# A change to a kernel

A Trainium2 kernel in raw Bass. Each change is traced through the code before it is run; then its result is given, and at the end why.

## The inputs

From the reference program:

~~~python
D_MODEL = 2048
BATCH = 1
SEQ = 512
DEPTH = 1
CHUNK = 64
N_PREV_CHUNKS = 8
BAND = N_PREV_CHUNKS + 1
REL_CLIP = 128
A_HEADS = 8
A_HEAD_DIM = 128
A_WIDTH = A_HEADS * A_HEAD_DIM
LRU_WIDTH = 512
LRU_BLOCKS = 8
LRU_BLOCK_DIM = LRU_WIDTH // LRU_BLOCKS
CONV_WIDTH = 4
LRU_C = 8.0
N_MEM = 256
C_HEADS = 4
C_HEAD_DIM = 128
C_WIDTH = C_HEADS * C_HEAD_DIM
MIX_WIDTH = A_WIDTH + LRU_WIDTH + C_WIDTH
IN_WIDTH = 3 * A_WIDTH + 2 * LRU_WIDTH + C_WIDTH
N_BRANCHES = 3
PEER_HEADS = 8
N_KEYS = 128
N_EXPERTS = N_KEYS * N_KEYS
PEER_QDIM = 256
PEER_HALF = PEER_QDIM // 2
PEER_TOPK = 16
TOK_BLOCK = 128
EPS = 1e-6
NEG = -1e30
kernel_name = "hybrid_chunk_attn_rglru_memxattn_peer"
~~~

The reference program's inputs, by name, type and shape:

~~~text
x: float32 [1, 512, 2048]
mem: float32 [1, 256, 2048]
norm1_g: float32 [2048]
w_in: float32 [2048, 4608]
attn_q_norm_g: float32 [128]
attn_k_norm_g: float32 [128]
rel_bias: float32 [8, 257]
conv_w: float32 [4, 512]
conv_b: float32 [512]
lru_wa: float32 [8, 64, 64]
lru_ba: float32 [512]
lru_wx: float32 [8, 64, 64]
lru_bx: float32 [512]
lru_lambda: float32 [512]
mem_norm_g: float32 [2048]
w_mem_kv: float32 [2048, 1024]
xq_norm_g: float32 [128]
xk_norm_g: float32 [128]
w_gate: float32 [2048, 6144]
b_gate: float32 [6144]
w_branch: float32 [2048, 2048]
w_o: float32 [2048, 2048]
norm2_g: float32 [2048]
w_peer_q: float32 [2048, 2048]
peer_keys: float32 [8, 2, 128, 128]
peer_u: float32 [16384, 2048]
peer_v: float32 [16384, 2048]
~~~

## The kernel

This version passes the check below. Parts that the changes do not touch are left out, as marked.

~~~python
from contextlib import ExitStack
import concourse.bass as bass
import numpy as np
from concourse import mybir
F32 = mybir.dt.float32
U32 = mybir.dt.uint32
F32R = mybir.dt.float32r
ALU = mybir.AluOpType
ACT = mybir.ActivationFunctionType
AX_X = mybir.AxisListType.X
P = 128
D = 2048
KC = D // P
S = 512
TT = S // P
MEM = 256
MT = MEM // P
CHUNK = 64
HA = 8
HC = 4
DH = 128
LC = 4
TAPS = 4
# ... lines 24 to 31 left out
NX = 16
# ... lines 33 to 46 left out
SLOTS = 4
# ... lines 48 to 59 left out
S_QC = T_QC - T_LRU
# ... lines 61 to 71 left out
W_PIECES, G_PIECES = 6, 4
# ... lines 73 to 77 left out
N_FIRST = sum(FIRST_ROWS)
N_DOT, N_ADD = 2 * JG + len(MORE_DOT), 2 * JG + len(MORE_ADD)
N_LOOP = 5
G_TURN, T_LAST, N_TURN = 6, 5, 10
# ... lines 82 to 90 left out
    before, behind, n = [[] for _ in range(NH)], [[] for _ in range(NH)], 2
# ... lines 92 to 101 left out
def parts_split(n, half=1):
    return n + 1 if isinstance(n, int) and n < R_V else 2 * n - R_V + half + 1
class Steps:
    def __init__(self, eng, sem):
        self.eng, self.sem, self.start, self.n, self.turn, self.per = eng, sem, 0, 0, None, 0
    def loop(self, turn, per, first=0):
        self.start, self.n, self.turn, self.per = self.start + self.n - first * per, 0, turn, per
# ... lines 109 to 111 left out
    def did(self, ins):
        ins.then_inc(self.sem, 1)
        self.n += 1
        return self.n
    def wait(self, n=None):
        n = self.start + (self.n if n is None else n)
        self.eng.wait_ge(self.sem, n if self.turn is None else self.turn * self.per + n)
def hybrid_block(nc, x_t, mem_t, g1, g2, gmem, head_g, w_memk, w_memv, w_qk, w_lru_in, w_v, rel_rev,
                 lru_w, lru_vec, w_mix, b_gate, w_o, w_pq, keys, w_exp, u_rows, v_rows, out_t):
    ctx = ExitStack()
    with ctx:
        def sb(name, shape, dt=F32):
            return ctx.enter_context(nc.sbuf_tensor(name, shape, dt))
        def sem(name):
            return ctx.enter_context(nc.semaphore(name))
        ones = sb("ones", [P, P])
        ident = sb("ident", [P, P])
        iota = sb("iota", [P, P])
        vecs = sb("vecs", [P, 3 * KC])
        hgain = sb("hgain", [P, 4])
        bgate = sb("bgate", [P, 3 * KC])
# ... lines 133 to 138 stand in the diff
        ssum = sb("ssum", [P, 2, TT])
        rinv = sb("rinv", [P, 2, TT])
        QM, KV, QC, GL, XL = 0, 4096, 12288, 14336, 16384
        MK, MV, TZ, Z = 18448, 19472, 20496, 22544
# ... lines 143 to 147 left out
        ring = [place(f"ring{i}", 64 + 8 * i, [16, P]) for i in range(SLOTS)]
# ... lines 149 to 156 left out
        w_hi = [place(f"w_hi{i}", 80 + 16 * i, [16, P], F32R) for i in range(2)]
        w_lo = [place(f"w_lo{i}", 88 + 16 * i, [16, P], F32R) for i in range(2)]
# ... lines 159 to 202 left out
        msq = at(QC, KC, MEM)
# ... lines 204 to 208 left out
        xl = at(XL, LC, S + TAPS - 1)
        mk = at(MK, HC, MEM)
        mv = at(MV, MT, HC * DH)
        rt = [at(Z + 1024 * i, S) for i in range(2)]
        sq = [at(Z + 1024 * i + 512, S) for i in range(2)]
        lw = at(TZ, 2, LC, P)
# ... lines 215 to 233 left out
        sumsq = at(Z, S)
        sqx = at(Z + 512, S)
        rt2 = at(Z + 1024, S)
        h2 = [at(Z + 1536 + 512 * i, S) for i in range(2)]
# ... lines 238 to 255 left out
        bank = [ctx.enter_context(nc.psum_tensor(f"bank{i}", [P, S], F32)) for i in range(8)]
        t_ps = [bank[4][:, :], bank[5][:, 0:3 * P], bank[6][:, 0:2 * P], bank[5][:, 3 * P:]]
        band_ps = [bank[0][:, 3 * P:], bank[2][:, 0:2 * P], bank[0][:, 0:3 * P], bank[1][:, :]]
        cross_ps = [bank[0][:, 0:MEM], bank[1][:, 0:MEM], bank[2][:, 0:MEM], bank[2][:, MEM:]]
# ... lines 260 to 262 left out
        x_dram = nc.dram_tensor("x_tokens", [NX, D], F32).ap()
# ... lines 264 to 267 left out
        const_made = sem("const_made")
        mem_sq, x_sq = sem("mem_sq"), sem("x_sq")
        mem_acc, x_acc = sem("mem_acc"), sem("x_acc")
        norm_ss = sem("norm_ss")
        norm_rt = sem("norm_rt")
        mem_h, h_ready = sem("mem_h"), sem("h_ready")
# ... lines 274 to 276 left out
        part_used = sem("part_used")
        branch_high, branch_ready = sem("branch_high"), sem("branch_ready")
        x_back, m_hi_ok, m_ready = sem("x_back"), sem("m_hi_ok"), sem("m_ready")
# ... lines 280 to 287 stand in the diff
        rel_in, rel_filled, rel_out, bias_in, bias_ok = (
            sem("rel_in"), sem("rel_filled"), sem("rel_out"), sem("bias_in"), sem("bias_ok"))
        class Attention:
# ... lines 291 to 306 left out
        x2_ok, x2_sq, x2_sum = sem("x2_ok"), sem("x2_sq"), sem("x2_sum")
        h2_ready = sem("h2_ready")
        h2_made, h2_hi = sem("h2_made"), sem("h2_hi")
# ... lines 310 to 315 stand in the diff
            sem("g_shift"), sem("g_exp"), sem("route_ok"), sem("route_tr"), sem("route_copied"))
        ident_ok, tok_mm, tok_copied = sem("ident_ok"), sem("tok_mm"), sem("tok_copied")
        acc_zero, gath_col, gath_free, gath_gelu, gath_act = (
# ... lines 319 to 334 left out
        def cross_s(e, q):
            return s_sb[e][:, MEM * q:MEM * (q + 1)]
# ... lines 337 to 342 left out
        def _(sync):
            def load(tile, src):
                if tile >= SLOTS:
                    sync.wait_ge(tile_done, tile - SLOTS + 1)
                slot = ring[tile % SLOTS][:, :, :].rearrange("p a b -> p (a b)")
# ... lines 348 to 353 left out
            for q in range(4):
                sync.dma_start(xT[:, 4 * q:4 * q + 4, :], x_t[:, 4 * q:4 * q + 4, :]).then_inc(x_in[q], 16)
            for k in range(1, HC):
# ... lines 357 to 362 stand in the diff
                sync.wait_ge(tile_done, T_MV + k + 1)
                load_half(k, w_lru_in[k])
            def load_pairs(w, split, first, turns):
                with sync.Fori(0, turns) as t:
                    for k in range(2):
                        sync.wait_ge(quarter_lo, 8 * t + 4 * (split + k + 1))
                        load_half(k, row(w, 2 * t + first + k))
# ... lines 370 to 382 left out
            def load_raw(m, src):
                sync.wait_ge(split_lo, m - 1)
                sync.dma_start(ring[m_slot][:, :, :].rearrange("p a b -> p (a b)"), src).then_inc(raw_in[m_slot], 16)
            for m_slot in range(2):
                sync.wait_ge(quarter_lo, 4 * (S_WO + KC - 1 + m_slot))
                sync.dma_start(ring[m_slot][:, :, :].rearrange("p a b -> p (a b)"), w_pq[m_slot]).then_inc(raw_in[m_slot], 16)
            def load_tile(n, src, slot, number=None):
                sync.wait_ge(split_lo, n - 1 if number is None else number)
                sync.dma_start(ring[slot][:, :, :].rearrange("p a b -> p (a b)"), src).then_inc(raw_in[slot], 16)
# ... lines 392 to 448 left out
            def load_gelus(g, a, pieces=range(G_PIECES)):
                tiles = JG // G_PIECES
                for p in pieces:
                    sync.dma_start(act_in[a][:, tiles * p:tiles * (p + 1), 0:ND],
                                   gel_dram[bass.ds(JG * g + tiles * p, tiles)].rearrange("j p n -> p j n")).then_inc(act_raw[a], 16)
# ... lines 454 to 503 left out
        def _(pool):
            nc.gpsimd.memset(ident[:, :], 0.0).then_inc(pool_step, 1)
            pool.iota(iota[:, :], [[1, P]], base=0, channel_multiplier=0,
                      allow_small_or_imprecise_dtypes=True).then_inc(const_made, 1)
# ... lines 508 to 515 stand in the diff
                    pool.wait_ge(quarter_hi, 4 * number + q + 1)
                    nc.gpsimd.tensor_tensor(p_lo[:, part, :], ring[slot][:, part, :], p_hi[:, part, :].bitcast(F32),
                                            ALU.subtract).then_inc(quarter_lo, 1)
            pool.wait_ge(tile_done, T_LRU)
# ... lines 520 to 528 left out
            def v_stage(h):
                if h < HA:
                    nc.gpsimd.tensor_copy(vs[h % 2], vA[:, :, h * DH:(h + 1) * DH]).then_inc(at_a.staged_v, 1)
                else:
                    j = h - HA
                    nc.gpsimd.tensor_copy(vs[h % 2][:, 0:MT, :], mv[:, :, j * DH:(j + 1) * DH]).then_inc(at_c.staged_v, 1)
            def fill_low(i):
                number, q = S_QC + 1 + i // 4, i % 4
                part = slice(4 * q, 4 * q + 4)
                pool.wait_ge(quarter_hi, 4 * number + q + 1)
                nc.gpsimd.tensor_tensor(p_lo[:, part, :], ring[number % 2][:, part, :], p_hi[:, part, :].bitcast(F32),
                                        ALU.subtract).then_inc(quarter_lo, 1)
# ... lines 541 to 547 left out
            pool.wait_ge(v_copied, MT + 2 * TT)
# ... lines 549 to 576 left out
            nc.gpsimd.memset(sumsq, 0.0).then_inc(x2_sum, 1)
            def add_square(c):
# ... lines 579 to 583 left out
                nc.gpsimd.tensor_tensor(sumsq, sumsq, sqx, ALU.add).then_inc(x2_sum, 1)
# ... lines 585 to 587 left out
                    add_square(2 * t + k)
            low_part(1, S_WO + KC - 1)
            add_square(KC - 2)
            def low(n, b):
# ... lines 592 to 597 stand in the diff
                for b in range(2):
                    low(2 * t + b, b)
            low(R_DVE - 1, (R_DVE - 1) % 2)
            pool.wait_ge(x_ready, 2)
            for k in range(NS):
                part, of = slice(NX * k, NX * k + NX), slice(NX * k, NX * k + NX)
                pool.dma_start(x_idx[part, :], x_of[P - NX:, of]).then_inc(x_put, 16)
                pool.dma_start(x_w[part, :], x_wof[P - NX:, of]).then_inc(x_put, 16)
            def column(index, i, b):
                nc.gpsimd.tensor_copy(g_col[b][:, :], index[:, bass.ds(i, 1), :].rearrange("p a h -> p (a h)")).then_inc(gath_col, 1)
            def gather(first, rows, index, t, following=None):
                for b in range(4):
                    pool.wait_ge(gath_col, 4 * t + b + 1 + first)
                    for half in range(2):
                        to = 2 * (b % 2) + half
                        pool.wait_ge(gath_free, 8 * t + 2 * b + half + 1 + 2 * first)
# ... lines 614 to 620 left out
            def gather_all(first, rows, index, count, following, begin=0):
                with pool.Fori(begin, count // 4 - 1) as t:
                    gather(first, rows, index, t)
                gather(first, rows, index, count // 4 - 1, following)
# ... lines 625 to 642 left out
        def _(act_e):
            def f(out, in_, func=ACT.Copy, **kw):
                return nc.scalar.activation(out, in_, func, **kw)
            for dst, src in ((vecs[:, 0:KC], g1), (vecs[:, KC:2 * KC], g2), (vecs[:, 2 * KC:], gmem),
# ... lines 647 to 663 stand in the diff
            def head_root(n, width, number):
                act_e.wait_ge(head_ss, number)
                f(rt[n % 2][:, 0:width], bank[4 + n % 2][:, 0:width], ACT.Sqrt, scale=1.0 / DH,
                  bias=eps[:, 0:1]).then_inc(head_rt, 1)
            for k in range(HC):
                act_e.wait_ge(tile_done, T_MK + k + 1)
                f(mk[:, k, :], bank[k][:, 0:MEM]).then_inc(acc_copied, 1)
                if k >= 2:
                    act_e.wait_ge(head_ss, k - 1)
                f(sq[k % 2][:, 0:MEM], bank[k][:, 0:MEM], ACT.Square).then_inc(head_sq, 1)
                if k >= 2:
                    act_e.wait_ge(head_ok, k - 1)
                if k == 0:
# ... lines 677 to 683 stand in the diff
                            rext[:, :].unsqueeze(1).to_broadcast([HA, P, EXT])).then_inc(rel_out, 16)
            for c in range(KC):
                act_e.wait_ge(h_made, c + 1)
                f(norm_hi[:, c, :], hT[:, c, :]).then_inc(h_high, 1)
            def high_part(slot, number, tiles, used, quarters=range(4)):
                act_e.wait_ge(pair_in[slot], 16 * tiles)
                for q in quarters:
                    if q < 3:
                        act_e.wait_ge(part_used, 3 * number + q - 2)
                    else:
                        act_e.wait_ge(tile_done, used)
                    part = slice(4 * q, 4 * q + 4)
                    f(p_hi[:, part, :], ring[slot][:, part, :]).then_inc(quarter_hi, 1)
            act_e.wait_ge(tile_done, T_MV + 3)
            act_e.wait_ge(pair_in[0], 16)
            for q in range(4):
                f(p_hi[:, 4 * q:4 * q + 4, :], ring[0][:, 4 * q:4 * q + 4, :]).then_inc(quarter_hi, 1)
            act_e.wait_ge(tile_done, T_MV + 4)
            for m in range(MT):
                f(mv[:, m, :], bank[2 + m][:, :]).then_inc(v_copied, 1)
            high_part(1, 1, 1, T_LRU + 1)
            act_e.wait_ge(vec_in, 16 * 6)
            act_e.wait_ge(lam_abs, 1)
# ... lines 707 to 713 stand in the diff
                two_ahead(T_LRU + k)
            act_e.wait_ge(h_ready, KC)
            def gate_pair(p):
                side = p // 2
                for k in (2 * (p % 2), 2 * (p % 2) + 1):
                    act_e.wait_ge(lru_mm, LC * side + k + 1)
                    if side and k == 0:
                        act_e.wait_ge(conv_ok, LC)
                    f((rg, ig)[side][:, k, :], bank[6 + k % 2][:, :], ACT.Sigmoid, bias=lvec[:, 5 + side, k:k + 1]
                      ).then_inc(lru_sig, 1)
                if side == 0:
                    act_e.wait_ge(sp_ok, 1)
                    for k in (2 * p, 2 * p + 1):
                        act_e.wait_ge(lru_sig, k + 1)
                        f(rg[:, k, :], rg[:, k, :], ACT.Tanh, scale=sp[:, 5, k:k + 1]).then_inc(lru_tanh, 1)
            for t in range(N_QK // 4):
                for k in range(4):
# ... lines 731 to 740 left out
                    if t == 2:
                        act_e.wait_ge(lru_m2, k + 1)
                        f(rg[:, k, :], rg[:, k, :], ACT.Sqrt).then_inc(lru_mult, 1)
# ... lines 744 to 767 left out
            def copies(h):
# ... lines 769 to 776 left out
                else:
                    for kt in range(MT):
                        act_e.wait_ge(at_c.turned, MT * (h - HA) + (MT if kt else 1))
                        f(pTc[kt], bank[4 + kt][:, :]).then_inc(at_c.probsT, 1)
            def fill_high(i):
                number, k = S_QC + 1 + i // 4, i // 4
# ... lines 783 to 793 left out
                if i % 4 == 2 and 1 <= k <= HC:
                    act_e.wait_ge(qc_ss, k)
                    f(fill_sq[(k - 1) % 2][:, :], fill_ps[(k - 1) % 2], ACT.Sqrt, scale=1.0 / DH,
                      bias=eps[:, 0:1]).then_inc(qc_rt, 1)
# ... lines 798 to 811 left out
            def chunk_gates(c):
                for b in range(3):
# ... lines 814 to 817 left out
                    f(sig[:, b, :], bank[b][:, :], ACT.Sigmoid, bias=bgate[:, bass.ds(KC * b + c, 1)]
# ... lines 819 to 831 left out
            merged_high(KC - 1)
            with act_e.Fori(0, KC // 2 - 1) as t:
                for k in range(2):
# ... lines 835 to 847 stand in the diff
            act_e.wait_ge(keys_in, 16)
            def high_ahead(n, b):
                act_e.wait_ge(raw_in[b], n * 8 + (32 - 8 * b))
                f(w_hi[b][:, :, :], ring[b][:, :, :]).then_inc(split_hi, 1)
            def gelu(e, n, b, first=False):
                act_e.wait_ge(tile_done, n + T_PQ + 1)
                if not first:
# ... lines 855 to 865 left out
            def third_high(q):
                part = slice(4 * q, 4 * q + 4)
                f(w_hi[0][:, part, :], ring[0][:, part, :]).then_inc(third_hi if q < 3 else split_hi, 1)
# ... lines 869 to 930 left out
            def high_half(n, b, half):
                part = slice(half * (KC // 2), (half + 1) * (KC // 2))
                f(w_hi[b][:, part, :], ring[b][:, part, :]).then_inc(split_hi, 1)
# ... lines 934 to 970 left out
        def _(dve):
            v = nc.vector
            st = Steps(dve, dve_step)
            def step(ins):
                st.did(ins)
                st.wait()
            v.memset(ones[:, :], 1.0).then_inc(const_made, 1)
            v.memset(eps[:, :], EPS).then_inc(const_made, 1)
            for q in range(1, 4):
                dve.wait_ge(mem_sq, q + 1)
                if q > 1:
# ... lines 982 to 993 stand in the diff
            v.scalar_tensor_tensor(out=sp[:, 0, :], in0=lam, scalar=-1.0, in1=lam, op0=ALU.mult, op1=ALU.max).then_inc(lam_abs, 1)
            def head_norm(n, dst, width, gain, number):
                dve.wait_ge(head_rt, number)
                r = rt[n % 2][:, 0:width]
                st.did(v.reciprocal(r, r))
                st.wait()
                v.scalar_tensor_tensor(out=dst, in0=dst, scalar=gain, in1=r, op0=ALU.mult, op1=ALU.mult
# ... lines 1001 to 1006 left out
            for k in range(HC):
                head_norm(k, mk[:, k, :], MEM, hgain[:, 3:4], k + 1)
                if k == 1:
                    dve.wait_ge(norm_rt, 2)
                    step(v.reciprocal(rtx, rtx))
            for c in range(KC + 1):
# ... lines 1013 to 1015 left out
                if c:
                    dve.wait_ge(h_high, c)
                    v.tensor_tensor(norm_lo[:, c - 1, :], hT[:, c - 1, :], norm_hi[:, c - 1, :].bitcast(F32),
                                    ALU.subtract).then_inc(h_ready, 1)
            dve.wait_ge(lam_exp, 1)
            y, z, z2, s4 = sp[:, 1, :], sp[:, 2, :], sp[:, 3, :], sp[:, 4, :]
            step(v.tensor_scalar(z, y, 2.0, None, ALU.add))
            step(v.reciprocal(z, z))
            step(v.tensor_tensor(z, z, y, ALU.mult))
# ... lines 1025 to 1073 left out
            def shift(e, q, row, scale, done):
                step(v.reduce_max(smax[:, e, q:q + 1], row, AX_X))
                v.tensor_scalar(nmax[:, e, q:q + 1], smax[:, e, q:q + 1], scale, None, ALU.mult).then_inc(done, 1)
            def take(h):
# ... lines 1078 to 1085 left out
                for i, q in enumerate(ORDER):
# ... lines 1087 to 1095 left out
                    if near:
                        st.wait()
                    dve.wait_ge(at_a.taken, TT * h + i + 1)
                    shift(e, q, row, -1.0, at_a.shifted)
            def scale(h):
# ... lines 1101 to 1136 left out
            for k in range(KC):
# ... lines 1138 to 1141 left out
                v.tensor_tensor(branch_lo[k], branches[k], branch_hi[k].bitcast(F32), ALU.subtract).then_inc(branch_ready, 1)
            def merge(c):
# ... lines 1144 to 1148 left out
                st.did(v.tensor_tensor(sig[:, 0, :], sig[:, 0, :], sig[:, 1, :], ALU.add))
                st.wait()
                v.tensor_tensor(merged[:, bass.ds(c, 1), :].rearrange("p a s -> p (a s)"), sig[:, 0, :], sig[:, 2, :],
                                ALU.add).then_inc(merged_ok, 1)
            def merged_low(c):
                dve.wait_ge(m_hi_ok, c + 1)
                v.tensor_tensor(h_lo[:, c, :], merged[:, c, :], h_hi[:, c, :].bitcast(F32), ALU.subtract
                                ).then_inc(m_ready, 1)
            with dve.Fori(0, KC - 1) as c:
                st.loop(c, 1)
                merge(c)
                st.end(KC - 1)
# ... lines 1161 to 1172 left out
            for k in range(4):
                if k == 3:
                    dve.wait_ge(split_hi, 1)
                    v.tensor_tensor(w_lo[1][:, :, :], ring[0][:, :, :], w_hi[1][:, :, :].bitcast(F32), ALU.subtract
                                    ).then_inc(split_lo, 1)
# ... lines 1178 to 1194 stand in the diff
                                    ).then_inc(h2_ready, 1)
            dve.wait_ge(const_made, 4)
            for q in range(4):
                part = slice(4 * q, 4 * q + 4)
                if q < 3:
                    dve.wait_ge(third_hi, q + 1)
                else:
                    dve.wait_ge(split_hi, 3)
                v.tensor_tensor(w_lo[0][:, part, :], ring[0][:, part, :], w_hi[0][:, part, :].bitcast(F32), ALU.subtract
                                ).then_inc(third_lo if q < 3 else split_lo, 1)
            v.tensor_copy(ident_r[:, :], ident[:, :]).then_inc(ident_ok, 1)
            dve.sem_inc(sc_free, 4)
            def best16(groups):
                def pause():
                    st.wait()
                    dve.sem_inc(wait_held, 1)
                dve.sem_inc(wait_held, 1)
                for half in (slice(0, 8), slice(8, 16)):
                    for s, val, idx in groups:
                        st.did(v.max(val[:, half], s))
                    pause()
                    for s, val, idx in groups:
                        st.did(v.max_index(idx[:, half], val[:, half], s))
                    pause()
                    if half.start == 0:
                        for s, val, idx in groups:
                            st.did(v.match_replace(s, val[:, half], s, LOWEST))
                        pause()
            with dve.Fori(0, PH // 2) as t:
                st.loop(t, 2 * (15 * TT + 10))
                for e in range(2):
# ... lines 1226 to 1241 left out
                    st.wait()
# ... lines 1243 to 1245 left out
                    st.wait()
                    for side in range(2):
                        dst = route[:, side, :, bass.ds(2 * t + e, 1), :].rearrange("p m a k -> p m (a k)")
                        st.did(v.reduce_sum(dst, pick[:, side, :, :].rearrange("p (m k) n -> p m k n", m=TT), AX_X))
                    st.wait()
# ... lines 1251 to 1253 left out
            v.tensor_tensor(gv, gv, gmx.unsqueeze(2).to_broadcast([P, TT * PH, TOPK]), ALU.subtract).then_inc(g_shift, 1)
# ... lines 1255 to 1271 left out
            v.reduce_sum(x_sel[:, :], ident[:, :].rearrange("p (s t) -> p t s", s=NS), AX_X).then_inc(x_ready, 1)
            dve.wait_ge(tok_mm, 1)
            dve.wait_ge(route_copied, 3)
            def low(b, number):
                dve.wait_ge(split_hi, number)
                v.tensor_tensor(w_lo[b][:, :, :], ring[b][:, :, :], w_hi[b][:, :, :].bitcast(F32), ALU.subtract
                                ).then_inc(split_lo, 1)
            dve.wait_ge(split_lo, R_DVE)
# ... lines 1280 to 1309 left out
            def low_half(b, n, half):
                part = slice(half * (KC // 2), (half + 1) * (KC // 2))
                dve.wait_ge(split_hi, parts_split(n, half))
                v.tensor_tensor(w_lo[b][:, part, :], ring[b][:, part, :], w_hi[b][:, part, :].bitcast(F32), ALU.subtract
                                ).then_inc(split_lo, 1)
            def weigh(g, a, j):
# ... lines 1316 to 1323 left out
                v.tensor_tensor(act_lo[a][:, j, 0:ND], raw, act_hi[a][:, j, 0:ND].bitcast(F32), ALU.subtract).then_inc(act_ok, 1)
# ... lines 1325 to 1391 left out
            def turn(g, q):
                if q < T_LAST:
                    first = N_FIRST + N_DOT * G_TURN
# ... lines 1395 to 1420 left out
            done = 0
            for n in range(R_TAB + NTB + 1, R_V + 2):
# ... lines 1423 to 1427 left out
                for i in range(done, done + FIRST_ROWS[n - R_TAB - NTB - 1]):
                    a_u_row(i)
                    done = i + 1
# ... lines 1431 to 1465 left out
        def _(pe):
            def mm(out, lhsT, rhs, start=True, stop=True):
                return nc.tensor.matmul(out, lhsT, rhs, start=start, stop=stop)
            def project(n, out, rhs):
                landed(pe, n)
                for k in range(KC):
                    ins = mm(out, ring[n % SLOTS][:, k, :], rhs(k), start=(k == 0), stop=(k == KC - 1))
                ins.then_inc(tile_done, 1)
            def head_sum(n, width, number):
                pe.wait_ge(head_sq, number)
# ... lines 1476 to 1484 stand in the diff
                ins = mm(bank[0][:, 0:MEM], ring[0][:, c, :], memT[:, c, :], start=(c == 0), stop=(c == KC - 1))
            ins.then_inc(tile_done, 1)
            for k in range(HC):
                if k:
                    project(T_MK + k, bank[k][:, 0:MEM], lambda c: memT[:, c, :])
                if k:
                    if k >= 3:
                        pe.wait_ge(head_rt, k - 2)
                    head_sum(k - 1, MEM, k)
                if k == 1:
                    pe.wait_ge(x_acc, 3)
                    pe.wait_ge(norm_rt, 1)
                    for c in range(4):
                        ins = mm(bank[6][:, :], ones[:, :], xsq[:, c, :], start=(c == 0), stop=(c == 3))
                    ins.then_inc(norm_ss, 1)
            pe.wait_ge(head_rt, HC - 2)
            head_sum(HC - 1, MEM, HC)
            pe.wait_ge(acc_copied, HC)
            pe.wait_ge(head_sq, HC)
            for n in range(4):
                landed(pe, T_MV + n)
                w = ring[n][:, :, :].rearrange("p (c a) b -> p c (a b)", c=4)
                for c in range(4):
                    for m in range(MT):
                        ins = mm(bank[2 + m][:, :], memT[:, 4 * n + c, m * P:(m + 1) * P], w[:, c, :],
                                 start=(n == 0 and c == 0), stop=(n == 3 and c == 3))
                ins.then_inc(tile_done, 1)
            def split_mm(out, wh, wl, rh, rl, start, stop):
                mm(out, wh, rh, start=start, stop=False)
                mm(out, wh, rl, start=False, stop=False)
                return mm(out, wl, rh, start=False, stop=stop)
            def project_split(number, out, r_hi, r_lo, between=None):
                for q in range(4):
                    pe.wait_ge(quarter_lo, 4 * number + q + 1)
# ... lines 1519 to 1525 left out
            def lru_gates(p):
                side = p // 2
                pe.wait_ge(lw_in, 64)
                for k in (2 * (p % 2), 2 * (p % 2) + 1):
# ... lines 1530 to 1532 left out
                    mm(bank[6 + k % 2][:, :], lw[:, side, k, :], xc[:, k, :]).then_inc(lru_mm, 1)
            for k in range(LC):
                if k == 2:
                    pe.wait_ge(v_copied, MT)
# ... lines 1537 to 1572 left out
            def head_scores(h):
                if h < HA:
                    pe.wait_ge(at_a.staged_q, h + 1)
                    pe.wait_ge(at_a.taken, TT * h)
                    for q in ORDER:
                        mm(band_ps[q], qs[h % 2][:, q * P:(q + 1) * P], kT[:, h, 0:(q + 1) * P]).then_inc(at_a.scores, 1)
                else:
# ... lines 1580 to 1583 left out
                    for q in range(TT):
                        mm(cross_ps[q], qs[h % 2][:, q * P:(q + 1) * P], mk[:, j, :]).then_inc(at_c.scores, 1)
            def turn(h):
# ... lines 1587 to 1590 left out
                else:
                    pe.wait_ge(at_c.probsT, MT * (h - HA))
# ... lines 1593 to 1609 left out
            def mix_head(h):
# ... lines 1611 to 1617 left out
                else:
                    j = h - HA
                    pe.wait_ge(at_c.staged_v, j + 1)
                    for kt in range(MT):
                        pe.wait_ge(at_c.probsT, MT * j + kt + 1)
                        ins = mm(bank[4][:, :], vs[e][:, kt, :], pTc[kt], start=(kt == 0), stop=(kt == MT - 1))
                    ins.then_inc(at_c.mixed, 1)
            def fill(i):
# ... lines 1626 to 1635 left out
                if q == 1 and 1 <= k <= HC:
                    pe.wait_ge(qc_sq, k)
                    mm(fill_ps[(k - 1) % 2], ones[:, :], fill_sq[(k - 1) % 2][:, :]).then_inc(qc_ss, 1)
            pe.wait_ge(v_copied, MT + TT)
            for h in range(2):
                head_scores(h)
                if h:
                    pe.wait_ge(v_copied, MT + 2 * TT)
# ... lines 1644 to 1654 left out
            with pe.Fori(0, KC) as c:
# ... lines 1656 to 1660 left out
                first = (0, HA, HA + LC, KC)
                for n in range(KC):
                    if n % 4 == 0:
                        pe.wait_ge(quarter_lo, 16 * c + 4 * (S_MIX + 3) + n // 4 + 1)
                    b = 2 if n >= first[2] else int(n >= first[1])
                    ins = split_mm(bank[3 + b][:, :], p_hi[:, n, :], p_lo[:, n, :], branch_hi[n], branch_lo[n],
                                   n == first[b], n + 1 == first[b + 1])
# ... lines 1668 to 1676 left out
            for k in range(1, 4):
                project_split(S_WO + k, bank[k][:, :], h_hi, h_lo)
            with pe.Fori(1, KC // 4) as t:
                for k in range(4):
# ... lines 1681 to 1689 stand in the diff
                for m in range(TT):
                    ins = mm(bank[4 + k][:, m * P:(m + 1) * P], qp[:, k, m * P:(m + 1) * P],
                             kys[:, bass.ds(n, 1), :].rearrange("p a n -> p (a n)"))
                ins.then_inc(pq_scores, 1)
            def query(t, k, n, b, first, pair=False):
                pe.wait_ge(split_lo, n + 1)
                for c in range(KC):
                    ins = split_mm(bank[k % 2][:, :], w_hi[b][:, c, :], w_lo[b][:, c, :], h_hi[:, c, :], h_lo[:, c, :],
# ... lines 1698 to 1703 left out
            def u_quarter(b, out, part):
                for c in range(4 * part, 4 * part + 4):
                    ins = split_mm(out, w_hi[b][:, c, :], w_lo[b][:, c, :], h_hi[:, c, 0:ND], h_lo[:, c, 0:ND],
                                   c == 0, c == KC - 1)
                return ins
            def u_tile(e, n, b, out, first=False, between=None):
                pe.wait_ge(split_lo, n + 1)
                if not first:
                    pe.wait_ge(u_gelu, e - 1)
                for part in range(4):
                    ins = u_quarter(b, out, part)
                    if part == 1 and between is not None:
                        between()
                ins.then_inc(tile_done, 1)
            def last_scores(t, k, first):
                if not first:
                    pe.wait_ge(sc_copied, 4 * t + k - 3)
                scores(4 * t + k, k)
            def two_heads(t, first):
                for h in range(2):
                    for side in range(2):
# ... lines 1725 to 1734 stand in the diff
                        ins.then_inc(tile_done, 1)
            for part in range(4):
                if part < 3:
                    pe.wait_ge(third_lo, part + 1)
                else:
                    pe.wait_ge(split_lo, 3)
                ins = u_quarter(0, bank[BANK_U[0]][:, 0:ND], part)
                if part in (1, 2):
                    scores(part - 1, part - 1)
            ins.then_inc(tile_done, 1)
            for side in range(2):
                query(0, 2 + side, 3 + side, (1 + side) % 2, False, True)
# ... lines 1747 to 1749 left out
            for j in range(JG):
                n = R_U1 + j
                u_tile(n - E_R, n, n % 2, bank[BANK_U[n % 2]][:, 0:ND])
                if j == TOK_AFTER:
                    pe.wait_ge(ident_ok, 1)
                    pe.wait_ge(sc_copied, 2 * PH)
                    for c in range(KC):
                        dst = bank[4 + c // 4][:, (c % 4) * P:(c % 4 + 1) * P]
                        mm(dst, h_hi[:, c, TM:], ident_r[:, :], start=True, stop=False)
                        ins = mm(dst, h_lo[:, c, TM:], ident_r[:, :], start=False, stop=True)
# ... lines 1760 to 1769 left out
            def tables(t, b, first, parts=4):
                n = 2 * t + b + R_TAB
                for q in range(4):
# ... lines 1773 to 1784 left out
                    if q == 0:
                        pe.wait_ge(split_lo, n + 1)
# ... lines 1787 to 1796 left out
            def x_tokens():
                pe.wait_ge(tab_copied, TAB_PARTS)
                for c in range(KC):
                    dst = bank[4 + c // 4][0:NX, (c % 4) * P:(c % 4 + 1) * P]
# ... lines 1801 to 1806 left out
            def v_product(a, c, j):
                b, part = (c // 2) % 2, JG * (c % 2) + j
                return split_mm(bank[4 + c % 4][:, 0:ND], w_hi[b][:, part, :], w_lo[b][:, part, :],
                                act_hi[a][:, j, 0:ND], act_lo[a][:, j, 0:ND], j == 0, j == JG - 1)
            def v_products(g, a, n0):
                for c in range(KC):
                    pe.wait_ge(split_lo, parts_split(n0 + c // 2, c % 2))
# ... lines 1814 to 1824 left out
            with nc.Fori(0, NG - LAG, engines=[pe.engine], head_slot={pe.engine: 0}) as g:
                for j in range(JG):
                    pe.wait_ge(u_gelu, JG * g + JG * LAG + j - 3)
                    for part in range(4):
                        if part % 2 == 0:
                            pe.wait_ge(split_lo, parts_split(2 * JG * g + R_V + j, part // 2))
# ... lines 1831 to 1856 left out
def layout(a):
# ... lines 1858 to 1861 left out
    lru_w = np.stack([a[n].reshape(LC, 2, 64, 64).transpose(1, 2, 0, 3) for n in ("lru_wa", "lru_wx")])
# ... lines 1863 to 1893 left out
~~~

## The check

Each version is built for the chip and then run in the instruction-level simulator with its race detector on. The run must end, and the outputs must be finite and agree with the reference within bounds. A version can fail by a data race, a semaphore race, a deadlock, NaN or inf, wrong values, a read of memory that it has not written, or a refusal by the build. The simulator fills memory that was never written with NaN and refuses most reads of bytes that still belong to an earlier tile. The race detector takes semaphore waits and drains, with what follows from them, as order. Queue order serves between TensorE's matmuls and transposes, except in the row-tile case below; on another engine it does not order a compute instruction's write after an earlier compute instruction's read, whatever the distance. It also counts as data races, when nothing orders them, two engines on one PSUM bank and 32-partition quadrant, reads included; two matmuls from different row tiles of one tiling mode into one bank and quadrant; and two Pool instructions in which different Q7 cores both read or both write the same 16 partitions, the cores being counted from each operand's start partition. A wait on an engine's compute instruction covers its earlier compute instructions. Most reads of SBUF or PSUM bytes last written under another tensor's name are refused, padding included.

## Change 1, to the kernel above

~~~diff
--- before.py
+++ after.py
@@ -133,6 +133,7 @@
         lvec = sb("lvec", [P, 8, LC])
         sp = sb("sp", [P, 6, LC])
         eps = sb("eps", [P, 1])
+        root = sb("root", [P, TT + 2])
         rext = sb("rext", [HA, EXT])
         smax = sb("smax", [P, 2, TT])
         nmax = sb("nmax", [P, 2, TT])
@@ -280,8 +281,8 @@
         acc_copied = sem("acc_copied")
         head_sq, head_ss, head_rt, head_ok = sem("head_sq"), sem("head_ss"), sem("head_rt"), sem("head_ok")
         lin_copied, v_copied = sem("lin_copied"), sem("v_copied")
-        xl_zero = sem("xl_zero")
-        lw_zero, lw_in = sem("lw_zero"), sem("lw_in")
+        zeroed = sem("zeroed")
+        lw_in = sem("lw_in")
         lam_abs, lam_exp, sp_ok = sem("lam_abs"), sem("lam_exp"), sem("sp_ok")
         conv_ok, lru_mm, lru_sig, lru_tanh, lru_m2, lru_mult, lru_ok = (
             sem("conv_ok"), sem("lru_mm"), sem("lru_sig"), sem("lru_tanh"), sem("lru_m2"), sem("lru_mult"), sem("lru_ok"))
@@ -310,6 +311,7 @@
         raw_in = [sem(f"raw_in{i}") for i in range(2)]
         split_hi, split_lo = sem("split_hi"), sem("split_lo")
         third_hi, third_lo, last_sq = sem("third_hi"), sem("third_lo"), sem("last_sq")
+        second_lo, diag_ok = sem("second_lo"), sem("diag_ok")
         keys_in, pq_copied, pq_scores, sc_copied, sc_free = (
             sem("keys_in"), sem("pq_copied"), sem("pq_scores"), sem("sc_copied"), sem("sc_free"))
         g_shift, g_exp, route_ok, route_tr, route_copied = (
@@ -357,6 +359,11 @@
                 load(T_MK + k, w_memk[k])
             for k in range(4):
                 load(T_MV + k, w_memv[k])
+            sync.wait_ge(zeroed, 2)
+            for side in range(2):
+                for half in range(2):
+                    sl = slice(64 * half, 64 * half + 64)
+                    sync.dma_start(lw[sl, side, :, sl], lru_w[side, half]).then_inc(lw_in, 16)
             def load_half(slot, src):
                 sync.dma_start(ring[slot][:, :, :].rearrange("p a b -> p (a b)"), src).then_inc(pair_in[slot], 16)
             for k in range(2):
@@ -508,8 +515,8 @@
             pool.wait_ge(pool_step, 1)
             pool.affine_select(out=ident[:, :], in_=ident[:, :], compare_op=ALU.not_equal, fill=1.0, base=0,
                                pattern=[[-1, P]], channel_multiplier=1).then_inc(const_made, 1)
-            nc.gpsimd.memset(xl[:, :, 0:TAPS - 1], 0.0).then_inc(xl_zero, 1)
-            nc.gpsimd.memset(lw, 0.0).then_inc(lw_zero, 1)
+            nc.gpsimd.memset(xl[:, :, 0:TAPS - 1], 0.0).then_inc(zeroed, 1)
+            nc.gpsimd.memset(lw, 0.0).then_inc(zeroed, 1)
             def low_part(slot, number):
                 for q in range(4):
                     part = slice(4 * q, 4 * q + 4)
@@ -592,6 +599,11 @@
                 pool.wait_ge(split_hi, n + 1)
                 nc.gpsimd.tensor_tensor(w_lo[b][:, :, :], ring[b][:, :, :], w_hi[b][:, :, :].bitcast(F32),
                                         ALU.subtract).then_inc(split_lo, 1)
+            pool.wait_ge(split_hi, 2)
+            for q in range(4):
+                part = slice(4 * q, 4 * q + 4)
+                nc.gpsimd.tensor_tensor(w_lo[0][:, part, :], ring[1][:, part, :], w_hi[0][:, part, :].bitcast(F32), ALU.subtract
+                                        ).then_inc(second_lo if q < 3 else split_lo, 1)
             pool.wait_ge(split_lo, 3)
             low(3, 1)
             with pool.Fori(2, R_DVE // 2) as t:
@@ -647,17 +659,13 @@
                              (hgain[:, :], head_g), (bgate[:, :], b_gate), (lvec[:, :, :], lru_vec)):
                 act_e.dma_start(dst, src).then_inc(vec_in, 16)
             act_e.dma_start(rext[:, P - 1:], rel_rev).then_inc(rel_in, 16)
-            act_e.wait_ge(lw_zero, 1)
-            for side in range(2):
-                for half in range(2):
-                    sl = slice(64 * half, 64 * half + 64)
-                    act_e.dma_start(lw[sl, side, :, sl], lru_w[side, half]).then_inc(lw_in, 16)
+            act_e.wait_ge(const_made, 4)
+            f(root[:, TT:TT + 1], eps[:, 0:1], ACT.Sqrt)
             for q in range(4):
                 act_e.wait_ge(mem_in[q], 16)
                 f(msq[:, 4 * q:4 * q + 4, :], memT[:, 4 * q:4 * q + 4, :], ACT.Square).then_inc(mem_sq, 1)
-            act_e.wait_ge(const_made, 4)
             act_e.wait_ge(norm_ss, 1)
-            f(rt[0][:, 0:MEM], bank[6][:, 0:MEM], ACT.Sqrt, scale=1.0 / D, bias=eps[:, 0:1]).then_inc(norm_rt, 1)
+            f(root[:, 0:MT], bank[6][:, 0:MT], ACT.Sqrt, scale=1.0 / D, bias=eps[:, 0:1]).then_inc(norm_rt, 1)
             for q in range(4):
                 act_e.wait_ge(x_in[q], 16)
                 f(xsq[:, 4 * q:4 * q + 4, :], xT[:, 4 * q:4 * q + 4, :], ACT.Square).then_inc(x_sq, 1)
@@ -677,7 +685,7 @@
                     act_e.wait_ge(mem_h, KC)
                 head_root(k, MEM, k + 1)
                 if k == 1:
-                    act_e.wait_ge(norm_ss, 2)
+                    act_e.wait_ge(norm_ss, 3)
                     f(rtx, bank[6][:, :], ACT.Sqrt, scale=1.0 / D, bias=eps[:, 0:1]).then_inc(norm_rt, 1)
             act_e.wait_ge(rel_filled, 1)
             act_e.dma_start(rel_dram.ap().rearrange("p h n -> h p n"),
@@ -707,7 +715,7 @@
             f(sp[:, 1, :], sp[:, 0, :], ACT.Exp, scale=-1.0).then_inc(lam_exp, 1)
             def two_ahead(n, quarters=range(4)):
                 high_part(n % 2, n + 2 - T_LRU, (n - T_LRU) // 2 + 2, n + 2, quarters)
-            act_e.wait_ge(xl_zero, 1)
+            act_e.wait_ge(zeroed, 1)
             for k in range(LC):
                 act_e.wait_ge(tile_done, T_LRU + k + 1)
                 f(xl[:, k, TAPS - 1:], bank[k][:, :]).then_inc(lin_copied, 1)
@@ -835,13 +843,14 @@
                     high_part(1 - k, 2 * t + S_WO + 1 + k, t + (S_WO + 1 + k) // 2 + 1, 2 * t + T_WO + k + 1)
             high_part(1, S_WO + KC - 1, (S_WO + KC) // 2, T_WO + KC - 1)
             act_e.dma_start(kys, keys).then_inc(keys_in, 16)
+            f(root[:, TT + 1:], eps[:, 0:1], ACT.Sqrt)
             act_e.wait_ge(raw_in[0], 16)
             f(w_hi[1][:, :, :], ring[0][:, :, :]).then_inc(split_hi, 1)
             act_e.wait_ge(raw_in[1], 16)
             act_e.wait_ge(tile_done, T_PQ)
             f(w_hi[0][:, :, :], ring[1][:, :, :]).then_inc(split_hi, 1)
-            act_e.wait_ge(norm_ss, 3)
-            f(rt2, bank[6][:, :], ACT.Sqrt, scale=1.0 / D, bias=eps[:, 0:1]).then_inc(norm_rt, 1)
+            act_e.wait_ge(norm_ss, 4)
+            f(root[:, 0:TT], bank[6][:, 0:TT], ACT.Sqrt, scale=1.0 / D, bias=eps[:, 0:1]).then_inc(norm_rt, 1)
             for c in range(KC):
                 act_e.wait_ge(h2_made, c + 1)
                 f(h_hi[:, c, :], h2[c % 2]).then_inc(h2_hi, 1)
@@ -982,12 +991,18 @@
                     dve.wait_ge(mem_acc, q - 1)
                 v.tensor_tensor(msq[:, 0:4, :], msq[:, 0:4, :], msq[:, 4 * q:4 * q + 4, :], ALU.add).then_inc(mem_acc, 1)
             dve.wait_ge(vec_in, 16 * 6)
-            dve.wait_ge(norm_rt, 1)
-            st.did(v.reciprocal(rt[0][:, 0:MEM], rt[0][:, 0:MEM]))
-            st.wait()
+            def diagonals(dst, number, done, tiles):
+                dve.wait_ge(norm_rt, number)
+                step(v.reciprocal(root[:, 0:tiles], root[:, 0:tiles]))
+                for m in range(tiles):
+                    v.tensor_scalar(dst[:, m * P:(m + 1) * P], ident[:, :], root[:, m:m + 1], None, ALU.mult
+                                    ).then_inc(diag_ok, 1)
+                dve.wait_ge(norm_ss, done)
+            dve.wait_ge(const_made, 4)
+            diagonals(rt[0], 1, 2, MT)
             for c in range(KC):
                 v.scalar_tensor_tensor(out=memT[:, c, :], in0=memT[:, c, :], scalar=vecs[:, 2 * KC + c:2 * KC + c + 1],
-                                       in1=rt[0][:, 0:MEM], op0=ALU.mult, op1=ALU.mult).then_inc(mem_h, 1)
+                                       in1=bank[7][:, 0:MEM], op0=ALU.mult, op1=ALU.mult).then_inc(mem_h, 1)
             dve.wait_ge(rel_in, 16)
             v.tensor_copy(rext[:, 0:P - 1], rext[:, P - 1:P].to_broadcast([HA, P - 1])).then_inc(rel_filled, 1)
             lam = lvec[:, 7, :]
@@ -1178,17 +1193,13 @@
                 add_x(KC // 4 - 1, k)
             dve.wait_ge(x2_ok, KC)
             v.tensor_tensor(h2[0], xT[:, KC - 1, :], xT[:, KC - 1, :], ALU.mult).then_inc(last_sq, 1)
-            dve.wait_ge(split_hi, 2)
-            v.tensor_tensor(w_lo[0][:, :, :], ring[1][:, :, :], w_hi[0][:, :, :].bitcast(F32), ALU.subtract
-                            ).then_inc(split_lo, 1)
-            dve.wait_ge(norm_rt, 3)
-            step(v.reciprocal(rt2, rt2))
+            diagonals(rt2, 3, 5, TT)
             for c in range(KC + 1):
                 if c < KC:
                     if c >= 2:
                         dve.wait_ge(h2_ready, c - 1)
                     v.scalar_tensor_tensor(out=h2[c % 2], in0=xT[:, c, :], scalar=vecs[:, KC + c:KC + c + 1],
-                                           in1=rt2, op0=ALU.mult, op1=ALU.mult).then_inc(h2_made, 1)
+                                           in1=bank[7][:, :], op0=ALU.mult, op1=ALU.mult).then_inc(h2_made, 1)
                 if c:
                     dve.wait_ge(h2_hi, c)
                     v.tensor_tensor(h_lo[:, c - 1, :], h2[(c - 1) % 2], h_hi[:, c - 1, :].bitcast(F32), ALU.subtract
@@ -1476,9 +1487,16 @@
                 mm(bank[4 + n % 2][:, 0:width], ones[:, :], sq[n % 2][:, 0:width]).then_inc(head_ss, 1)
             pe.wait_ge(const_made, 4)
             pe.wait_ge(mem_acc, 3)
-            for c in range(4):
-                ins = mm(bank[6][:, 0:MEM], ones[:, :], msq[:, c, :], start=(c == 0), stop=(c == 3))
+            for m in range(MT):
+                for c in range(4):
+                    ins = mm(bank[6][:, m:m + 1], msq[:, c, m * P:(m + 1) * P], ones[:, 0:1], start=(c == 0), stop=(c == 3))
             ins.then_inc(norm_ss, 1)
+            def spread_roots(diag, first, tiles):
+                for m in range(tiles):
+                    pe.wait_ge(diag_ok, first + m + 1)
+                    ins = mm(bank[7][:, m * P:(m + 1) * P], ones[:, :], diag[:, m * P:(m + 1) * P])
+                ins.then_inc(norm_ss, 1)
+            spread_roots(rt[0], 0, MT)
             landed(pe, T_MK)
             for c in range(KC):
                 pe.wait_ge(mem_h, c + 1)
@@ -1681,9 +1699,12 @@
                     pe.wait_ge(x2_ok, 4 * t + k - 3)
                     project_split(4 * t + S_WO + k, bank[k][:, :], h_hi, h_lo)
             pe.wait_ge(x2_sum, KC)
-            mm(bank[6][:, :], ones[:, :], sumsq, start=True, stop=False)
             pe.wait_ge(last_sq, 1)
-            mm(bank[6][:, :], ones[:, :], h2[0], start=False, stop=True).then_inc(norm_ss, 1)
+            for m in range(TT):
+                mm(bank[6][:, m:m + 1], sumsq[:, m * P:(m + 1) * P], ones[:, 0:1], start=True, stop=False)
+                ins = mm(bank[6][:, m:m + 1], h2[0][:, m * P:(m + 1) * P], ones[:, 0:1], start=False, stop=True)
+            ins.then_inc(norm_ss, 1)
+            spread_roots(rt2, MT, TT)
             pe.wait_ge(keys_in, 16)
             def scores(n, k):
                 pe.wait_ge(pq_copied, n + 1)
@@ -1725,10 +1746,15 @@
                         query(t, 2 * h + side, 6 * t + 3 * h + side, (h + side) % 2, first)
                     u_tile(2 * t + h, 6 * t + 3 * h + 2, h, bank[BANK_U[h]][:, 0:ND], first,
                            lambda: last_scores(t, 2 * h + 1, first))
-            pe.wait_ge(split_lo, 2)
+            pe.wait_ge(split_lo, 1)
             for c in range(KC):
                 pe.wait_ge(h2_ready, c + 1)
                 for k in range(2):
+                    if k and c % 4 == 0:
+                        if c < 12:
+                            pe.wait_ge(second_lo, c // 4 + 1)
+                        else:
+                            pe.wait_ge(split_lo, 2)
                     ins = split_mm(bank[k][:, :], w_hi[1 - k][:, c, :], w_lo[1 - k][:, c, :], h_hi[:, c, :], h_lo[:, c, :],
                                    c == 0, c == KC - 1)
                     if c == KC - 1:
~~~

### Trace

1. The diff in order.
   - New tensor `root` [P, 6].
   - `xl_zero` and `lw_zero` merge into `zeroed`; `second_lo` and `diag_ok` are new.
   - The four `lw` DMAs move from ACT to sync, behind `zeroed` 2.
   - Pool's two memsets increment `zeroed`.
   - Pool takes the split of `ring[1]` into `w_lo[0]` in quarters, incrementing `second_lo` three times and then `split_lo`.
   - ACT gets two small `Sqrt` calls on `root` columns 4 and 5; its mem and last norm roots shrink to `root[:, 0:MT]` and `root[:, 0:TT]`, and its `norm_ss` waits become 3 and 4.
   - DVE gets `diagonals`, writing `rt[0]` and `rt2`, and reads `bank[7]` in both norms; its own split of `ring[1]` is removed.
   - PE forms sums as single columns of `bank[6]`, spreads diagonals into `bank[7]`, and waits `split_lo` 1, `second_lo` 1 to 3 and `split_lo` 2.

2. Mem norm arithmetic. `mm(bank[6][:, m:m + 1], msq[:, c, m * P:(m + 1) * P], ones[:, 0:1], ...)` gives [128,1] per token tile. For m=0, c runs 0..3, then m=1 starts. The second start clears the bank's written bits but not column 0's data, as the Trainium skill's "PSUM — Partial Sum Buffer" states, and group 0 is already complete. The diagonal under ones as lhsT puts root[t] in every row of column t. The values match the old broadcast.

3. Counts of `norm_ss`: mem sums 1, mem spread 2, x sums 3, last sums 4, last spread 5. ACT waits 1, 3, 4; DVE waits 2 and 5. `diag_ok`: mem gives 1..2, and the last gives 3..6 with first=MT=2. `norm_rt` keeps 1, 2, 3. All agree.

4. Does anything read unwritten bytes? `ident` and `eps`: `const_made` reaches 4 from two DVE memsets, iota and affine_select, and both DVE and ACT wait 4. `root[:, 0:2]` and `root[:, 0:4]` come from ACT before `norm_rt`; the reciprocal goes through `step`, so the scalar reads follow a wait. Columns 4 and 5 are written and never read. Closed.

5. Is `bank[7]` shared at a bad time? In mem, PE waits `mem_h` up to 16 before it goes on, which covers the DVE reads. At the end, `scores` with k=3 would write `bank[4 + 3]`, but the first query loop has waited `h2_ready` 16, after every DVE read of `bank[7]`. The printed later users close this.

6. Reuse of `rt[0]` and `h2[0]`. ACT rewrites `rt[0]` in `head_root(0, ...)` after `head_ss` 1, a later PE matmul than the spread. DVE rewrites `h2[0]` after `norm_ss` 5, which follows the PE reads of `h2[0]`. Both are ordered. Each DVE instruction has one PSUM tensor input, which is legal.

7. `zeroed`: Pool's xl memset is first, lw's second. ACT waits 1 for xl and sync waits 2 for lw. Both increments come from one engine in sequence. PE still waits `lw_in` 64. Sync's preceding waits concern only mem tiles, which do not need `lw`, so no cycle appears.

8. The split moved to Pool. Old order of increments of `split_lo`: DVE tile 0 (in k == 3), DVE tile 1, DVE tile 2, all on one engine. New order: DVE tile 0, Pool tile 1, DVE tile 2. Is Pool's increment ordered after DVE's first?

9. Pool's predecessors. Before the new block come `low_part(1, S_WO + KC - 1)` and `add_square(KC - 2)`, square number 14. Its wait is left out, but the x it squares is ready at the 15th x2 tile, DVE's k=2. Then `pool.wait_ge(split_hi, 2)`. ACT's second `split_hi` needs `raw_in[1]` and `tile_done` T_PQ. The last W_O projection is t=3, k=3 and waits `x2_ok` 12+3-3 = 12. None of these depends on DVE's k == 3 split, which comes between the 15th and 16th `add_x`.

10. DVE's side: in k == 3 it waits `split_hi` 1, then subtracts `ring[0]` into `w_lo[1]` and increments `split_lo`. text: No wait in it mentions Pool's quarters. Once `split_hi` is 2, the DVE increment and Pool's q=3 increment are unordered. Either may make the value 1.

11. Does this matter at PE? `pe.wait_ge(last_sq, 1)` comes earlier, and `last_sq` is a DVE instruction issued after the split, so its wait covers the split. At `pe.wait_ge(split_lo, 1)` DVE's increment is known. The wait for 2 needs both. PE's data is safe; which increment made the first unit remains open for the semaphore.

12. Does another waiter use 1? Sync: `sync.wait_ge(split_lo, m - 1)` in `load_raw`, likewise `n - 1` in `load_tile`. Raw tile 2 goes into `ring[0]`, which `third_high` reads, so its wait is `split_lo` ≥ 1. The call itself is left out, but both helpers give that number. The threshold is meant to say DVE has finished reading `ring[0]`. Pool's increment only says `ring[1]` was read. Sync has no printed wait on `last_sq`, its waits just before the raw loads being on `quarter_lo`.

13. A schedule: DVE is delayed before its k == 3 subtract, ACT raises `split_hi` to 2, Pool finishes four quarters and makes `split_lo` 1. Sync then loads tile 2 over `ring[0]` while DVE has yet to read it. In usual timing DVE's 2048 elements finish before Pool's square and four quarters, so values are probably right, but nothing enforces it.

14. The third increment: DVE's tile 2 follows `third_hi` and `split_hi` 3. ACT's overwrite of `w_hi[0]` must follow PE's use of tile 1; the wait itself is left out. PE's `second_lo` waits 1, 2, 3 at c = 0, 4, 8 and `split_lo` 2 at c = 12 match Pool's four parts. No further fault in the counts.

15. Weighing. The norm rewrite holds together. The fault is `split_lo` with two unordered producers and a wait at 1 that either can meet. It is a semaphore ambiguity first; the possible overwrite of `ring[0]` is its data-race consequence. The forecast is a semaphore race, with a data race as the less likely report.

Verdict before the run: it fails with a semaphore race (chance of passing: 14 in 100).

### Result

The version failed with a semaphore race.

~~~text
SemaphoreRace: Pool (I-1384) increments semaphore 199:split_lo from 1 to 2 and is not ordered after SP (I-359)'s wait for it >= 1, which can be met by DVE (I-5563) (incremented it to 1) and also by this update: on hardware the wait may pass after either.
~~~

## Trying a fix

Steps 10 and 12 found it: SP I-359 waits `split_lo` >= 1, which DVE I-5563 or Pool I-1384, likely the q=3 quarter, can meet. Pool's increment must follow DVE's, so Pool needs its own wait for 1; SP's threshold is already right.

~~~diff
--- before.py
+++ after.py
@@ -601,4 +601,5 @@
                                         ALU.subtract).then_inc(split_lo, 1)
             pool.wait_ge(split_hi, 2)
+            pool.wait_ge(split_lo, 1)
             for q in range(4):
                 part = slice(4 * q, 4 * q + 4)
~~~

Only DVE can make `split_lo` 1, and Pool's increment to 2 now follows it, so no wait for 1 is ambiguous. DVE's `k == 3` split needs `split_hi` 1 and nothing from Pool's quarters, so no cycle appears. DVE's third increment likely follows PE's wait for 2 through ACT's left-out wait. No count or space changes. The remaining risk is a second fault in the moved split or the norm rewrite, hidden by this one. Chance of passing: 82 in 100.

The patched version passed the check.

The run confirms that the added wait cures the race in the simulator; the patched version was not run on a chip. It stands before all four quarters although only the fourth raises `split_lo`, so the first three, too, now start only after DVE's subtract, which this semaphore rule does not ask for. The cause's "must follow DVE's" is too strong: an increment ordered after SP's wait would also be safe. A try guessed at ACT's left-out wait, marked likely.

## Why change 1 failed

An increment that a wait does not count is safe when ordered after that wait or after the increments it counted, the check's rule. Before the change, DVE's program order gave that. The Trainium skill's "Trainium Architecture — The Big Picture" says engines run in parallel and synchronize only through semaphores, so a chip could load over `ring[0]` before a late DVE reads it (not run).

The trace in hindsight. The forecast was right: steps 8 to 10 found the two unordered increments, and step 12 decided the case by naming the SP wait at 1. Step 9 rests on a left-out wait in `add_square`, step 12 on the left-out call of the loader, and step 14 on a left-out wait before `w_hi[0]` is overwritten. The patched version's pass settles, for the simulator, the doubts about the diagonals, `bank[7]`, `root` and `zeroed`. The overwrite of step 13 is a consequence of the same fault, and the added wait removes it.

To carry over. When one increment of a shared counting semaphore moves to another engine, list every wait at each lower value and check, for each that known increments do not already meet, that the moved increment is ordered after that wait or after the increments that it counts, and check the old engine's later increments in the same way against the waits that count the moved one; program order no longer gives this.
